# A change to a kernel

A Trainium2 kernel in raw Bass. Each change is traced through the code before it is run; then its result is given, and at the end why.

## The inputs

From the reference program:

~~~python
D_MODEL = 1024
BATCH = 1
SEQ = 256
DEPTH = 2
DEC_BATCH = 8
DEC_SEQ = 8
PAST_LEN = 2048
PAGE_SIZE = 128
BRANCH_W = D_MODEL
N_BRANCH = 3
D_FF = ((8 * D_MODEL // 3 + 127) // 128) * 128
CHUNK = 128
EPS = 1e-6
RET_HEADS = 8
RET_DK = BRANCH_W // RET_HEADS
RET_DV = BRANCH_W // RET_HEADS
RET_GN_EPS = 1e-5
ROPE_BASE = 10000.0
SSM_HEADDIM = 64
SSM_HEADS = BRANCH_W // SSM_HEADDIM
SSM_GROUPS = 2
SSM_STATE = 128
CONV_W = 4
CONV_DIM = BRANCH_W + 2 * SSM_GROUPS * SSM_STATE
RWKV_HEADDIM = 64
RWKV_HEADS = BRANCH_W // RWKV_HEADDIM
LORA_W = 64
LORA_A = 64
LORA_G = 128
RWKV_PROJ = 3 * BRANCH_W + LORA_W + LORA_A + LORA_G
RWKV_GN_EPS = 64e-5
N_MEM = 256
X_HEADS = 4
X_HEAD_DIM = D_MODEL // X_HEADS
RET_PROJ = 4 * BRANCH_W
SSM_PROJ = BRANCH_W + CONV_DIM + SSM_HEADS
GATE_PROJ = N_BRANCH * D_MODEL
PROJ = RET_PROJ + SSM_PROJ + RWKV_PROJ + GATE_PROJ
PROJ_SPLITS = [RET_PROJ, RET_PROJ + SSM_PROJ, RET_PROJ + SSM_PROJ + RWKV_PROJ]
~~~

## The kernel

This version passes the check below. Parts that the changes do not touch are left out, as marked.

~~~python
from contextlib import ExitStack, nullcontext
import math
import numpy as np
import concourse.bass as bass
from concourse import mybir
from concourse.alu_op_type import AluOpType as ALU
F32, F32R = mybir.dt.float32, mybir.dt.float32r
ACT = mybir.ActivationFunctionType
AX_X = mybir.AxisListType.X
P = 128
D = 1024
KT = D // P
L = 2
# ... lines 14 to 18 left out
EPS, RET_EPS, RWKV_EPS = 1e-6, 1e-5, 64e-5
# ... lines 20 to 29 left out
RING = 4
CW = 3 + TP + NS * (3 + SL)
_at = 0
PF = {}
# ... lines 34 to 44 left out
BASE = {}
_n = 0
for _s, _c in SEGS:
    BASE[_s] = _n
    _n += _c
CHUNKS = _n
RAW = ("pad", "pad2", "pad3")
AHEAD = 2
SPLIT = []
# ... lines 54 to 57 left out
FILLS = {"fill_rwkv": 0, "fill_ssd": 20}
FILLED = 40
STAGES = 2
RANK = {_p: _i for _i, _p in enumerate(SPLIT)}
AW = 34952
# ... lines 63 to 65 left out
XSCALE = float(D // NX) ** -0.5
gate_base = {"ffa13": 0, "ffa2": 0, "ffb13": FT, "ffb2": FT}
# ... lines 68 to 83 stand in the diff
    first = -two((s // 2 == t // 2) & (s % 2 == 0) & (t % 2 == 1))
    for pre, own in (("", s >= 0), ("s_", same)):
# ... lines 86 to 123 left out
CONST = {}
_n = 0
_tables = constants()
for _k, _v in _tables.items():
# ... lines 128 to 139 stand in the diff
        return self.hits
class Engine:
    def __init__(self, eng, own):
        self.eng, self.own, self.n = eng, own, 0
    def __call__(self, ins):
        self.n += 1
        ins.then_inc(self.own, 1)
        self.eng.wait_ge(self.own, self.n)
    def mark(self, ins, marks, name):
        value = marks.hit(name)
        ins.then_inc(marks.sem, 1)
        self.eng.wait_ge(marks.sem, value)
    def wait(self, marks, name):
        self.eng.wait_ge(marks.sem, marks.value[name])
    def restart(self):
        self.eng.sem_clear(self.own)
        self.n = 0
NORMS = ["ffa", "mix", "mem", "xattn", "ffb"]
# ... lines 158 to 160 left out
PARTS = range(4)
# ... lines 162 to 266 left out
def build(nc, ins, outs):
    with ExitStack() as ctx:
        def sem(name):
            return ctx.enter_context(nc.semaphore(name))
        ring = ctx.enter_context(nc.sbuf_tensor("ring", [P, RING, D], F32))
        w_high = ctx.enter_context(nc.sbuf_tensor("w_high", [P, AHEAD, D], F32R))
# ... lines 273 to 277 left out
        const = ctx.enter_context(nc.sbuf_tensor("const", [P, NCONST], F32))
# ... lines 279 to 285 left out
        gp = ctx.enter_context(nc.psum_tensor("gemm_banks", [P, RING, 512], F32))
# ... lines 287 to 294 left out
        class Region:
            def __init__(self, at=0, end=AW):
                self.at, self.end = at, end
# ... lines 298 to 311 left out
        def PR(name, i=0, parts=P):
            a, _ = PF[name]
            if isinstance(i, int):
                return par[0:parts, a + i:a + i + 1]
            return par[0:parts, bass.ds(i + a, 1)]
# ... lines 317 to 332 left out
        nroot, ninv = R(T), R(T)
# ... lines 334 to 361 left out
        S = split(flat(mixed)[:, 24 * T:24 * T + KT * C64], KT, C64)
# ... lines 363 to 408 left out
        seg, sco = R(2, 4, P), R(2, 4, P)
# ... lines 410 to 434 left out
        qm23 = R(2, 8, C64)
        otk = R(2, 2 * P)
# ... lines 437 to 451 stand in the diff
                ("shift_stored", 1), ("x_stored", 1), ("x_back", 1), ("ssd_stored", 1), ("ssd_back", 1), ("z_back", 1), ("vg_back", 1), ("gates_back", 2), ("stored", SAVES)]}
        def arrived(eng, layer, name, count=None):
# ... lines 454 to 466 stand in the diff
        n_add = marks("squares_added", ["mix", "mem", "xattn", "ffb", "next"])
        n_root = marks("norm_roots", NORMS)
        n_full = marks("normed", [(t, part) for t in NORMS for part in PARTS])
        high_here = marks("high_parts", [(t, part) for t in PAIRS for part in PARTS])
        low_here = marks("low_parts", [(t, part) for t in PAIRS for part in PARTS])
# ... lines 472 to 475 left out
        rw = {e: marks(f"rwkv_{n}", rwkv_steps(e)) for e, n in (("P", "products"), ("V", "vector"), ("A", "copies"))}
# ... lines 477 to 482 left out
        cv_a = marks("conv_silu", list(range(CB)))
        ss = {e: marks(f"ssd_{n}", ssd_steps(e)) for e, n in (("P", "products"), ("V", "vector"), ("A", "scalar"))}
# ... lines 485 to 492 stand in the diff
                for d in range(step):
                    if d == at_:
                        work(i, c)
                    if whole or start + c + AHEAD + d in RANK:
                        split_chunk(i, unit, start + c + AHEAD + d)
# ... lines 498 to 502 left out
            for c in range(max(n, 0) * unit, count, step):
                turn(0, c, False)
        def gate_bank(c):
            return gp[:, 1 + c % 3, 0:T]
        def fill_bank(seg, c):
# ... lines 508 to 523 stand in the diff
                n = src.shape[-1]
                sp.dma_start(ring[:, slot, 0:n], src[layer, at]).then_inc(w_here[slot], 16)
# ... lines 526 to 532 stand in the diff
                    src, at0 = (ins["w2"], at2) if name in ("ffa2", "ffb2") else (ins["w"], at8)
                    b = BASE[name]
                    if name in RAW:
                        for c in range(b, b + count):
                            sp.wait_ge(chunk_done, c - RING + 1)
                            sp.sem_inc(w_here[c % RING], 16)
                        continue
# ... lines 540 to 547 stand in the diff
                        load(layer, (b + done) % RING, src, at0 + done, b + done - RING + 1)
                        if filled[0][1] == b + done - RING:
                            store(*filled.pop(0))
# ... lines 551 to 557 left out
                    if src is ins["w2"]:
                        at2 += count
                    else:
# ... lines 561 to 584 stand in the diff
                for c in range(AHEAD):
                    weights(0, RING, BASE[seg] + c)
# ... lines 587 to 593 stand in the diff
                pool.wait_ge(psum_free, evacuated["ffa2"])
                first_weights("rwkv")
                pool.memset(bd, 0.0).then_inc(blocks_zeroed, 1)
                pool.wait_ge(n_full.sem, n_full.value[("mix", PARTS[-1])])
                pool.dma_start(lora_w, ins["lora"][l]).then_inc(dma["lora_here"][0], 16)
                pool.dma_start(outs["x"], x).then_inc(dma["x_stored"][0], 16)
                fill("rwkv", AHEAD, RT // 2)
                arrived(pool, l, "x_stored")
                pool.dma_start(conv_s, ins["conv"][l]).then_inc(dma["conv_here"][0], 16)
                fill("rwkv", RT // 2, RT)
                fill("fill_rwkv", 0, AHEAD + 2)
                pool.wait_ge(pre_v.sem, pre_v.value["mixed"])
                pool.dma_start(outs["shift"][l], sh_out).then_inc(dma["shift_stored"][0], 16)
                fill("fill_rwkv", AHEAD + 2, PREP_FILLS + AHEAD)
                for c in range(NCH):
                    for g in GROUPS:
                        pool.wait_ge(rw["V"].sem, rw["V"].value[(c, "done", g)])
                    for b in (2 * c, 2 * c + 1):
                        pool.dma_start(sample_state(b), ins["rwkv"][l, b]).then_inc(dma["rwkv_states_here"][0], 16)
                pool.wait_ge(rw["A"].sem, rw["A"].value[(NCH - 1, "scaled", GROUPS[-1])])
                n += save(outs["p_rwkv"][l], S)
                fill("fill_rwkv", PREP_FILLS + AHEAD, 19)
                pool.wait_ge(rw["V"].sem, rw["V"].value[("updated", KT - 1)])
# ... lines 617 to 621 left out
                pool.sem_inc(rw_saved, 1)
                fill("ssm", AHEAD, 1 + CB)
                fill("fill_ssd", 0, AHEAD)
                for s in range(STAGES):
                    pool.wait_ge(fill_stored[s], 16 * (KT // STAGES))
                pool.wait_ge(hn_v.sem, hn_v.value[("rw", "done")])
                pool.dma_start(z, outs["fill"][:, 0:KT]).then_inc(dma["z_back"][0], 16)
                for b in SAMPLES:
                    pool.dma_start(ssS[:, b], ins["ssm"][l, b]).then_inc(dma["ssd_states_here"][0], 16)
                pool.wait_ge(cv_first.sem, cv_first.value[CB - 1])
# ... lines 632 to 636 left out
                pool.wait_ge(ss["V"].sem, ss["V"].value[(1, "state")])
# ... lines 638 to 651 left out
                pool.wait_ge(rt["V"].sem, rt["V"].value[(1, 1, "out")])
                n += save(outs["p_ret"][l], Sp)
                for j in range(4):
                    if j == 1:
                        for s in range(STAGES):
                            pool.wait_ge(fill_stored[s], 16 * (FILLED // STAGES))
                        pool.wait_ge(hn_v.sem, hn_v.value[("ret", "done")])
                        pool.dma_start(gates[2], outs["fill"][:, 4 * KT:5 * KT]).then_inc(dma["gates_back"][0], 16)
                        arrived(pool, l, "ssd_stored")
                        arrived(pool, l, "x_stored")
                        pool.dma_start(rb_back, outs["ssd"]).then_inc(dma["ssd_back"][0], 16)
                    pool.wait_ge(rt["V"].sem, rt["V"].value[("update", j)])
                    for b in (j, j + 4):
                        n += save(outs["s_ret"][l, b], Sr[:, b])
                pool.dma_start(gates[1], outs["fill"][:, 3 * KT:4 * KT]).then_inc(dma["gates_back"][0], 16)
                arrived(pool, l, "stored", n)
                pool.dma_start(x, outs["x"]).then_inc(dma["x_back"][0], 16)
                pool.dma_start(mem, ins["mem"]).then_inc(dma["mem_here"][0], 16)
                def load_k(b):
                    pool.dma_start(kc[b], ins["kc"][l, b]).then_inc(dma[f"k_here{b}"][0], 16)
                def load_v(b):
                    pool.dma_start(vc[b], ins["vc"][l, b]).then_inc(dma[f"v_here{b}"][0], 16)
                pool.wait_ge(psum_free, evacuated["rwkv_out"])
# ... lines 675 to 678 left out
                pool.wait_ge(psum_free, evacuated["memk"])
                n += save(outs["mk"][l], kT)
                pool.wait_ge(psum_free, evacuated["memv"])
                n += save(outs["mv"][l], vf)
                pool.wait_ge(low_here.sem, low_here.value[("xattn", PARTS[-1])])
# ... lines 684 to 686 left out
                pool.wait_ge(at["P"].sem, at["P"].value[("v", 1)])
                load_k(3)
                load_v(3)
                pool.wait_ge(psum_free, evacuated["xq"])
                load_k(4)
                load_v(4)
                for b in (6, 7):
                    pool.wait_ge(at["P"].sem, at["P"].value[("s", 2 * NX + b - 6)])
                    load_k(b)
                for b in (5, 6, 7):
                    pool.wait_ge(at["P"].sem, at["P"].value[("o", 2 * NX + b - 5)])
# ... lines 698 to 707 stand in the diff
            def projection(seg, n=T, tag=None):
                b, count = BASE[seg], dict(SEGS)[seg]
# ... lines 710 to 716 stand in the diff
                            if k % 2 == 0:
                                need(high_here, (tag, k // 2))
                            mm(dst, w_high[:, slot, w(k)], in_high[:, k, 0:n], start=(k == 0), stop=False)
                        pe.wait_ge(weights_split, c + (RANK[b] + 1))
# ... lines 721 to 726 left out
                        ins_.then_inc(high_used, 1)
                        ins_ = mm(dst, w_low[:, slot, w(KT - 1)], in_high[:, KT - 1, 0:n], start=False, stop=True)
                    else:
# ... lines 730 to 732 left out
                        pe.wait_ge(weights_split, c + (RANK[b] + 1))
                        for k in range(KT):
                            ins_ = mm(dst, w_low[:, slot, w(k)], in_high[:, k, 0:n], start=False, stop=(k == KT - 1))
                            if k == 0:
                                ins_.then_inc(high_used, 1)
                    ins_.then_inc(chunk_done, 3 if seg == "rwkv" and first == "last" else 1)
# ... lines 739 to 751 left out
            def square_sums(seg, sq):
                need(n_add, ADDED[seg])
                mm(mp[:, 0, 0:T], K("ones"), sq[:, 0], start=True, stop=False)
                pe.wait_ge(squared, SQUARED[seg] + KT)
                ins_ = mm(mp[:, 0, 0:T], K("ones"), sq[:, KT - 1], start=False, stop=True)
                if seg == "ffb2":
# ... lines 758 to 764 stand in the diff
                    pe.wait_ge(weights_high, RANK[pos] + 1)
                    if seg == "fill_ssd" or c >= PREP_FILLS:
                        pe.wait_ge(psum_free, RING + pos)
                    elif c < 2:
# ... lines 769 to 775 stand in the diff
                        mm(dst, w_high[:, slot, w], in_low[:, k], start=False, stop=False)
                    pe.wait_ge(weights_split, RANK[pos] + 1)
                    for k in range(KT):
                        w = slice(k * P, (k + 1) * P)
                        ins_ = mm(dst, w_low[:, slot, w], in_high[:, k], start=False, stop=(k == KT - 1))
                        if k == 0:
                            ins_.then_inc(high_used, 1)
                    ins_.then_inc(chunk_done, 1)
                filled[seg] += count
            def fill_evacuated(seg):
                pe.wait_ge(psum_free, RING + BASE[seg] + filled[seg])
            def second_ff(seg):
# ... lines 788 to 794 stand in the diff
                            pe.wait_ge(acts_low, g0 + k + 1)
                        if k == 0 and i >= RING:
                            pe.wait_ge(psum_free, RING + b + 2 * (i - RING + 1))
                        dst, w = gp[:, i % RING, 0:T], slice(j * P, (j + 1) * P)
                        mm(dst, w_high[:, slot, w], act_high[:, k], start=(k == 0), stop=False)
                        mm(dst, w_high[:, slot, w], act_low[:, k], start=False, stop=False)
                    pe.wait_ge(weights_split, RANK[b] + c + 1)
                    for j, i, k in here:
                        dst, w = gp[:, i % RING, 0:T], slice(j * P, (j + 1) * P)
                        ins_ = mm(dst, w_low[:, slot, w], act_high[:, k], start=False, stop=(k == FT - 1))
                        if j == 0:
                            ins_.then_inc(high_used, 1)
                    ins_.then_inc(chunk_done, 3 if c == FT - 1 and seg == "ffa2" else 1)
# ... lines 808 to 811 left out
            def need(m, name):
                pe.wait_ge(m.sem, m.value[name])
# ... lines 814 to 836 left out
            def gate_chunks(start, end):
                for c in range(start, end):
# ... lines 839 to 845 stand in the diff
                        mm(dst, w_high[:, slot, w], in_low[:, k], start=False, stop=False)
                    pe.wait_ge(weights_split, RANK[pos] + 1)
                    for k in range(KT):
                        w = slice(k * P, (k + 1) * P)
                        ins_ = mm(dst, w_low[:, slot, w], in_high[:, k], start=False, stop=(k == KT - 1))
                        if k == 0:
                            ins_.then_inc(high_used, 1)
                    ins_.then_inc(chunk_done, 1)
# ... lines 854 to 1196 left out
            def attention():
# ... lines 1198 to 1253 left out
                                              tile_position=(0, 32 * hd_), skip_group_check=True)
                    hit(ins_, M, (name, u))
# ... lines 1256 to 1268 stand in the diff
                projection("ssm")
                pe.wait_ge(psum_free, evacuated["ssm"])
                pe.sem_inc(chunk_done, 3)
# ... lines 1272 to 1285 left out
                projection("xo", tag="xo")
                square_sums("xo", nsq)
# ... lines 1288 to 1297 stand in the diff
            def rsqrt(root, sums_, inv, m, name):
# ... lines 1299 to 1312 stand in the diff
                if tag != "ffa":
                    act_.wait_ge(chunk_done, BASE[PAIRS[tag]])
                for part in PARTS:
                    if full is not None:
                        need(full, (tag, part))
# ... lines 1318 to 1324 stand in the diff
                    need(n_sum, tag)
                rsqrt(nroot, mp[:, 0, 0:T], ninv, n_root, tag)
            def square(seg, sq, i, evacuations):
                act_.wait_ge(psum_free, RING + BASE[seg] + evacuations)
                f(sq[:, i], x[:, i], ACT.Square).then_inc(squared, 1)
# ... lines 1330 to 1333 left out
            def silus(seg):
                b, g0 = BASE[seg], gate_base[seg]
                def silu(i, c):
                    act_.wait_ge(chunk_done, i * RING + (b + c + 1))
                    f(sil[:, c // 2 % 2, :], gp[:, c % RING, 0:T], ACT.Silu).then_inc(gated, 1)
                    weights(i, RING, b + c + AHEAD)
                    weights(i, RING, b + c + AHEAD + 1)
                    act_.wait_ge(psum_free, i * RING + (RING + b + c + 2))
                    f(act_high[:, i * 2 + c // 2, :], act[:, i * 2 + c // 2, :], ACT.Copy).then_inc(acts_high, 1)
                n = 2 * FT // RING - 1
                with act_.Fori(0, n) as i:
                    for c in range(0, RING, 2):
                        silu(i, c)
                for c in range(n * RING, 2 * FT, 2):
# ... lines 1348 to 1353 stand in the diff
                    for i in range(KT):
# ... lines 1355 to 1362 stand in the diff
                    act_.wait_ge(chunk_done, pos + 1)
                    if i >= STAGES:
                        act_.wait_ge(fill_stored[i % STAGES], 16 * (i // STAGES))
                    f(stage[:, i % STAGES], fill_bank(seg, c), ACT.Copy).then_inc(psum_free, 1)
                    weights(0, RING, pos + AHEAD)
                filled[seg] += count
            def rwkv_columns():
# ... lines 1370 to 1377 left out
                def keys(i):
                    act_.wait_ge(psum_free, RING + b + 3 + i)
# ... lines 1380 to 1382 left out
                for c in range(RT):
                    if c == 2:
                        act_.wait_ge(psum_free, RING + b + 2)
# ... lines 1386 to 1561 left out
            def retention():
                V, A, M = rt["V"], rt["A"], rt["P"]
                arrived(act_, layer, "vg_back")
                act_.wait_ge(psum_free, evacuated["ret"])
# ... lines 1566 to 1579 left out
            def attention():
                V, A, M = at["V"], at["A"], at["P"]
                for name, u in att_steps("A"):
# ... lines 1583 to 1592 left out
                    if name == "t":
                        need(M, ("t", u))
                        if u >= 2:
# ... lines 1596 to 1610 stand in the diff
                rwkv()
                ssm_columns()
# ... lines 1613 to 1632 left out
                act_.wait_ge(psum_free, evacuated["rwkv_out"])
# ... lines 1634 to 1647 left out
                arrived(act_, layer, "stored", SAVES)
                squares("xo", nsq)
# ... lines 1650 to 1665 stand in the diff
                dve.wait_ge(m.sem, m.value[name])
            def scale_all(dst, src, gain, inv, marked=None, m=None):
                for k in range(KT):
                    ins_ = stt(dst[:, k, :], src[:, k, :], PR(gain, k), inv, ALU.mult, ALU.mult)
                    if m is not None and k == KT - 1:
                        V_.mark(ins_, m, marked)
                    elif m is not None:
# ... lines 1673 to 1681 stand in the diff
                    weights(0, RING, BASE[seg] + c)
            def low_parts(tag, src):
                for part in PARTS:
                    g = slice(2 * part, 2 * part + 2)
# ... lines 1686 to 1694 left out
            def evacuate(seg, body, step=1, count=None, start=0, split_chunk=weights):
# ... lines 1696 to 1698 left out
                def work(i, c):
                    dve.wait_ge(chunk_done, i * RING + (b + c + step))
# ... lines 1701 to 1710 left out
            def gated_product(seg):
                b, g0 = BASE[seg], gate_base[seg]
                def product(i, c):
                    j = c // 2 % 2
                    weights(i, RING, b + c + AHEAD)
                    dve.wait_ge(chunk_done, i * RING + (b + c + 2))
                    dve.wait_ge(gated, i * 2 + (g0 + c // 2 + 1))
                    a = act[:, i * 2 + c // 2, :]
                    tt(a, sil[:, j], gp[:, (c + 1) % RING, 0:T], ALU.mult).then_inc(psum_free, 2)
                    weights(i, RING, b + c + AHEAD + 1)
                    dve.wait_ge(acts_high, i * 2 + (g0 + c // 2 + 1))
                    tt(act_low[:, i * 2 + c // 2, :], a, act_high[:, i * 2 + c // 2, :].bitcast(F32), ALU.subtract).then_inc(acts_low, 1)
# ... lines 1723 to 2179 left out
            def attention():
                V, A, M = at["V"], at["A"], at["P"]
                for name, u in att_steps("V"):
# ... lines 2183 to 2200 left out
                    if name == "o" and kind == "s":
                        need(M, ("turn", u))
                        t0_ = TP + 32 * (a // 4)
                        for d in range(2):
# ... lines 2205 to 2217 stand in the diff
                weights(0, RING, BASE["ffa13"])
                low_parts("ffa", h)
                weights(0, RING, BASE["ffa13"] + 1)
# ... lines 2221 to 2226 stand in the diff
                arrived(dve, layer, "shift_here")
                V_(tt(sh_in, sh_in, each(par[:, PF["mu"][0]:PF["mu"][0] + RT], NS), ALU.mult))
# ... lines 2229 to 2231 left out
                dve.wait_ge(psum_free, evacuated["ssm"])
                dve.sem_inc(psum_free, 3)
                ssd()
                dve.wait_ge(weights_split, RANK[BASE["ret"]] + AHEAD)
# ... lines 2236 to 2259 left out
                evacuate_squared("xo", nsq)
                normed("ffb", x, h, ninv)
# ... lines 2262 to 2271 stand in the diff
def _untile(a):
    *lead, p, k, n = a.shape
# ... lines 2274 to 2277 left out
def kernel(**inputs):
# ... lines 2279 to 2299 left out
        src = {"final_norm": lambda: np.tile(g["final_norm"][None], (L, 1)),
               "ssm_d": lambda: np.repeat(g["ssm_d"], 64, axis=1),
               "conv_w": lambda: g["ssm_conv_w"].reshape(L, -1), "conv_b": lambda: g["ssm_conv_b"]}
# ... lines 2303 to 2330 left out
    ins = {k[3:]: nc.dram_tensor(k, v.shape, F32, kind="ExternalInput").ap() for k, v in arrays.items()}
    outs = {k: nc.dram_tensor("out_" + k, v, F32, kind="ExternalOutput").ap() for k, v in shapes.items()}
# ... lines 2333 to 2347 left out
    return tuple(np.ascontiguousarray(r) for r in res)
~~~

## The check

Each version is built for the chip and then run in the instruction-level simulator with its race detector on. The run must end, and the outputs must be finite and agree with the reference within bounds. A version can fail by a data race, a semaphore race, a deadlock, NaN or inf, wrong values, a read of memory that it has not written, or a refusal by the build. The simulator fills memory that was never written with NaN and refuses most reads of bytes that still belong to an earlier tile. The race detector takes semaphore waits and drains, with what follows from them, as order. Queue order serves between TensorE's matmuls and transposes, except in the row-tile case below; on another engine it does not order a compute instruction's write after an earlier compute instruction's read, whatever the distance. It also counts as data races, when nothing orders them, two engines on one PSUM bank and 32-partition quadrant, reads included; two matmuls from different row tiles of one tiling mode into one bank and quadrant; and two Pool instructions in which different Q7 cores both read or both write the same 16 partitions, the cores being counted from each operand's start partition. A wait on an engine's compute instruction covers its earlier compute instructions. Most reads of SBUF or PSUM bytes last written under another tensor's name are refused, padding included.

## Change 1, to the kernel above

~~~diff
--- before.py
+++ after.py
@@ -68,16 +68,16 @@
 def constants():
     c = {}
     i = np.arange(P)
+    c["ones"] = np.ones((P, P))
+    c["eps"] = np.tile([[EPS, RET_EPS, RWKV_EPS, 10 * np.log(2)]], (P, 1))
     c["ident"] = np.eye(P)
     c["ident2"] = np.concatenate([np.eye(64), np.eye(64)])
-    c["ones"] = np.ones((P, P))
     c["bones"] = np.kron(np.eye(2), np.ones((64, 64)))
     pos = np.concatenate([np.arange(TP), np.tile(PAST + np.arange(SL), NS)]).astype(np.float32)
     fr = np.float32(10000.0) ** (-np.arange(64, dtype=np.float32) / np.float32(64))
     ang = (pos[None, :] * fr[:, None].astype(np.float32)).astype(np.float32)
     c["cos"] = np.tile(np.cos(ang), (2, 1))
     c["sin"] = np.concatenate([np.sin(ang), -np.sin(ang)])
-    c["eps"] = np.tile([[EPS, RET_EPS, RWKV_EPS, 10 * np.log(2)]], (P, 1))
     s, t = np.arange(64)[:, None], np.arange(64)[None, :]
     two = lambda m: np.concatenate([m, m]).astype(np.float64)
     same = s // SL == t // SL
@@ -128,12 +128,17 @@
     CONST[_k] = (_n, _v.shape[1])
     _n += _v.shape[1]
 NCONST = _n
+EARLY = CONST["ones"][1] + CONST["eps"][1]
+COUNTS = ["chunk_done", "psum_free", "weights_high", "weights_split", "high_used", "gated", "own_act", "own_dve", "acts_high",
+          "acts_low", "squared", "blocks_zeroed", "rw_saved"]
 class Marks:
-    def __init__(self, sem, names):
-        self.sem = sem
+    def __init__(self, sems, names):
+        self.sems, self.sem = sems, None
         self.value = {n: i + 1 for i, n in enumerate(names)}
         self.hits = 0
         assert len(self.value) == len(names)
+    def begin(self, layer):
+        self.sem, self.hits = self.sems[layer], 0
     def hit(self, name):
         self.hits += 1
         assert self.value[name] == self.hits, (name, self.value[name], self.hits)
@@ -437,15 +442,21 @@
         hsrc["ret"] = ra
         hsq = split(flat(qkvg)[:, 0:KT * T], KT, T)
         hroot = split(flat(qkvg)[:, KT * T:2 * KT * T], KT, T)
-        chunk_done, psum_free = sem("chunk_done"), sem("psum_free")
-        w_here = [sem(f"weights_here{s}") for s in range(RING)]
-        weights_high, weights_split, high_used = sem("weights_high"), sem("weights_split"), sem("high_used")
-        gated, own_act, own_dve = sem("gated"), sem("own_act"), sem("own_dve")
-        acts_high, acts_low = sem("acts_high"), sem("acts_low")
-        x_here = sem("x_here")
-        waits_taken, blocks_zeroed = sem("waits_taken"), sem("blocks_zeroed")
-        rw_saved = sem("rw_saved")
-        fill_stored = [sem(f"fill_stored{s}") for s in range(STAGES)]
+        counts = [{n: sem(f"{n}{l}") for n in COUNTS} for l in range(L)]
+        weights_here = [[sem(f"weights_here{l}_{s}") for s in range(RING)] for l in range(L)]
+        stores_done = [[sem(f"fill_stored{l}_{s}") for s in range(STAGES)] for l in range(L)]
+        chunk_done = psum_free = weights_high = weights_split = high_used = gated = own_act = own_dve = None
+        acts_high = acts_low = squared = blocks_zeroed = rw_saved = w_here = fill_stored = None
+        x_here, early_here, const_here = [sem(f"x_here{part}") for part in PARTS], sem("early_here"), sem("const_here")
+        waits_taken = sem("waits_taken")
+        def begin(l):
+            nonlocal chunk_done, psum_free, weights_high, weights_split, high_used, gated, own_act, own_dve
+            nonlocal acts_high, acts_low, squared, blocks_zeroed, rw_saved, w_here, fill_stored
+            (chunk_done, psum_free, weights_high, weights_split, high_used, gated, own_act, own_dve,
+             acts_high, acts_low, squared, blocks_zeroed, rw_saved) = [counts[l][n] for n in COUNTS]
+            w_here, fill_stored = weights_here[l], stores_done[l]
+            for m in all_marks:
+                m.begin(l)
         dma = {n: (sem(n), 16 * c) for n, c in
                [("par_here", 1), ("shift_here", 1), ("conv_here", 1), ("lora_here", 1), ("rwkv_states_here", NS), ("ssd_states_here", NS),
                 ("ret_states_here", NS), ("rettab_here", 1), ("mem_here", 1), *((f"{kv}_here{b}", 1) for kv in "kv" for b in range(NS)),
@@ -454,13 +465,12 @@
             s, whole = dma[name]
             eng.wait_ge(s, layer * whole + (whole if count is None else 16 * count))
             eng.sem_inc(waits_taken, 1)
-        squared, first_squares, first_added, layer_sums = sem("squared"), sem("first_squares"), sem("first_added"), sem("layer_sums")
+        first_squares, first_added, layer_sums = sem("first_squares"), sem("first_added"), sem("layer_sums")
         final_root, final_inv, final_done = (sem(f"final_{n}") for n in ("root", "inv", "done"))
-        layer_done, next_layer, sp_own, final_out = (sem("layer_done"), sem("next_layer"), sem("sp_own"),
-                                                     sem("final_out"))
+        final_out = sem("final_out")
         all_marks = []
         def marks(name, items):
-            m = Marks(sem(name), items)
+            m = Marks([sem(f"{name}{l}") for l in range(L)], items)
             all_marks.append(m)
             return m
         n_sq, n_sum = marks("norm_squares", ["mem"]), marks("norm_sums", SUMS)
@@ -485,8 +495,6 @@
         rt = {e: marks(f"ret_{n}", ret_steps(e)) for e, n in (("P", "products"), ("V", "vector"), ("A", "scalar"))}
         gate_open = marks("gate_sigmoids", [0, 1, 2])
         at = {e: marks(f"att_{n}", att_steps(e)) for e, n in (("P", "products"), ("V", "vector"), ("A", "scalar"))}
-        layer_sems = ([chunk_done, psum_free, weights_high, weights_split, high_used, gated, acts_high, acts_low, squared, own_act, own_dve] + w_here + [blocks_zeroed, rw_saved] + fill_stored
-                      + [m.sem for m in all_marks])
         evacuated = {s: RING + BASE[s] + c for s, c in SEGS}
         def splits(eng, split_chunk, start, count, work, unit=RING, step=1, at_=0):
             def turn(i, c, whole):
@@ -508,16 +516,21 @@
             if seg == "fill_ssd":
                 return gp[:, RING - 1, 0:T]
             return gp[:, RING - 2 + (c % 2 if c < PREP_FILLS else 0), 0:T]
-        def low_free(eng, i, unit, pos):
+        def low_free(eng, l, i, unit, pos):
             if not isinstance(i, int):
                 eng.wait_ge(chunk_done, i * unit + (pos - AHEAD + 1))
             elif RANK[pos] >= AHEAD:
                 eng.wait_ge(chunk_done, SPLIT[RANK[pos] - AHEAD] + 1)
+            elif l:
+                eng.wait_ge(counts[l - 1]["chunk_done"], SPLIT[RANK[pos] - AHEAD] + 1)
         block = ctx.enter_context(nc.Block())
         @block.sync
         def _(sp):
-            sp.dma_start(x, ins["x"]).then_inc(x_here, 16)
-            sp.dma_start(const[:], ins["const"]).then_inc(x_here, 16)
+            for part in PARTS:
+                g = slice(2 * part, 2 * part + 2)
+                sp.dma_start(x[:, g], ins["x"][:, g]).then_inc(x_here[part], 16)
+                if part == 0:
+                    sp.dma_start(const[:, 0:EARLY], ins["const"][:, 0:EARLY]).then_inc(early_here, 16)
             def load(layer, slot, src, at, wait):
                 if wait is not None:
                     sp.wait_ge(chunk_done, wait)
@@ -526,7 +539,8 @@
             def store(i, pos):
                 sp.wait_ge(psum_free, RING + pos + 1)
                 sp.dma_start(outs["fill"][:, i], stage[:, i % STAGES]).then_inc(fill_stored[i % STAGES], 16)
-            with sp.Fori(0, L) as layer:
+            for layer in range(L):
+                begin(layer)
                 at8 = at2 = 0
                 filled = []
                 for name, count in SEGS:
@@ -540,8 +554,12 @@
                     done = 0
                     if b == 0:
                         for c in range(RING):
+                            if layer:
+                                sp.wait_ge(counts[layer - 1]["chunk_done"], CHUNKS - (CHUNKS - 1 - c) % RING)
                             load(layer, c, src, c, None)
                         done = RING
+                        if layer == 0:
+                            sp.dma_start(const[:, EARLY:], ins["const"][:, EARLY:]).then_inc(const_here, 16)
                     if name in FILLS:
                         filled = [(FILLS[name] + c, b + c) for c in range(count)]
                     while filled and done < count:
@@ -561,24 +579,20 @@
                         at8 += count
                 for s in range(STAGES):
                     sp.wait_ge(fill_stored[s], 16 * (FILLED // STAGES))
-                sp.wait_ge(layer_done, (layer + 1) * 4)
-                sp.sem_inc(sp_own, 1)
-                for s in layer_sems:
-                    sp.sem_clear(s)
-                sp.sem_inc(next_layer, 1)
-        def layer_end(eng, layer):
-            eng.sem_inc(layer_done, 1)
-            eng.wait_ge(next_layer, layer + 1)
-            eng.sem_inc(sp_own, 1)
+            for part in PARTS:
+                g = slice(2 * part, 2 * part + 2)
+                sp.wait_ge(final_done, part + 1)
+                sp.dma_start(outs["y"][:, g], h[:, g]).then_inc(final_out, 16)
+            sp.wait_ge(final_out, 16 * len(PARTS))
         @block.gpsimd
         def _(pool):
             def save(dst, src):
                 pool.dma_start(dst, src).then_inc(dma["stored"][0], 16)
                 return 1
             def weights(i, unit, pos):
-                slot = RANK[pos] % AHEAD
+                slot = (RANK[pos] + l) % AHEAD
                 pool.wait_ge(weights_high, i * unit + (RANK[pos] + 1))
-                low_free(pool, i, unit, pos)
+                low_free(pool, l, i, unit, pos)
                 nc.gpsimd.tensor_tensor(w_low[:, slot], ring[:, pos % RING, 0:D], w_high[:, slot].bitcast(F32),
                                         ALU.subtract).then_inc(weights_split, 1)
             def first_weights(seg):
@@ -587,7 +601,10 @@
             def fill(seg, start, end):
                 for c in range(start, end):
                     weights(0, RING, BASE[seg] + c)
-            with pool.Fori(0, L) as l:
+            for l in range(L):
+                if l:
+                    pool.wait_ge(n_full.sem, n_full.value[("ffb", PARTS[-1])])
+                begin(l)
                 n = 0
                 pool.dma_start(par[:], ins["par"][l]).then_inc(dma["par_here"][0], 16)
                 pool.dma_start(sh_in, ins["shift"][l]).then_inc(dma["shift_here"][0], 16)
@@ -698,10 +715,6 @@
                     load_v(b)
                 arrived(pool, l, "stored", n)
                 arrived(pool, l, "shift_stored")
-                layer_end(pool, l)
-            pool.wait_ge(final_done, 1)
-            pool.dma_start(outs["y"], h).then_inc(final_out, 16)
-            pool.wait_ge(final_out, 16)
         @block.tensor
         def _(pe):
             mm, tr = nc.tensor.matmul, nc.tensor.transpose
@@ -710,7 +723,7 @@
                 def chunk(s, c, first):
                     pe.wait_ge(weights_high, c + (RANK[b] + 1))
                     pe.wait_ge(psum_free, c + (b + 1))
-                    slot, dst = (RANK[b] + s) % AHEAD, gp[:, s, 0:n]
+                    slot, dst = (RANK[b] + s + layer) % AHEAD, gp[:, s, 0:n]
                     w = lambda k: slice(k * P, (k + 1) * P)
                     if first is True and tag:
                         for k in range(KT):
@@ -758,7 +771,6 @@
                     ins_.then_inc(layer_sums, 1)
                 else:
                     hit(ins_, n_sum, ADDED[seg])
-            filled = dict.fromkeys(FILLS, 0)
             def fill(seg, count):
                 for c in range(filled[seg], filled[seg] + count):
                     pos = BASE[seg] + c
@@ -769,7 +781,7 @@
                         pe.wait_ge(psum_free, RING + BASE["rwkv"] + RT - 2)
                     else:
                         pe.wait_ge(psum_free, RING + pos - 1)
-                    slot, dst = RANK[pos] % AHEAD, fill_bank(seg, c)
+                    slot, dst = (RANK[pos] + layer) % AHEAD, fill_bank(seg, c)
                     for k in range(KT):
                         w = slice(k * P, (k + 1) * P)
                         mm(dst, w_high[:, slot, w], in_high[:, k], start=(k == 0), stop=False)
@@ -788,7 +800,7 @@
                 b, g0 = BASE[seg], gate_base[seg]
                 for c in range(FT):
                     pe.wait_ge(weights_high, RANK[b] + c + 1)
-                    slot = (RANK[b] + c) % AHEAD
+                    slot = (RANK[b] + c + layer) % AHEAD
                     here = [(j, *divmod(c * KT + j, FT)) for j in range(KT)]
                     for j, i, k in here:
                         if i == 0:
@@ -839,7 +851,7 @@
                     pos = BASE["gates"] + c
                     pe.wait_ge(weights_high, RANK[pos] + 1)
                     pe.wait_ge(psum_free, RING + (pos - 2 if c >= 3 else BASE["gates"]))
-                    slot, dst = RANK[pos] % AHEAD, gate_bank(c)
+                    slot, dst = (RANK[pos] + layer) % AHEAD, gate_bank(c)
                     for k in range(KT):
                         w = slice(k * P, (k + 1) * P)
                         mm(dst, w_high[:, slot, w], in_high[:, k], start=(k == 0), stop=False)
@@ -1256,13 +1268,17 @@
                 for name, u in att_steps("P"):
                     run(name, u)
                 need(V, ("o", len(UNITS) - 1))
-            pe.wait_ge(x_here, 32)
+            pe.wait_ge(early_here, 16)
             pe.wait_ge(first_added, 3)
             mm(mp[:, 0, 0:T], K("ones"), nsq[:, 0], start=True, stop=False)
             mm(mp[:, 0, 0:T], K("ones"), nsq[:, 1], start=False, stop=True).then_inc(layer_sums, 1)
-            with pe.Fori(0, L) as layer:
+            for layer in range(L):
+                begin(layer)
+                filled = dict.fromkeys(FILLS, 0)
                 projection("ffa13", tag="ffa")
                 pe.wait_ge(psum_free, evacuated["ffa13"])
+                if layer == 0:
+                    pe.wait_ge(const_here, 16)
                 second_ff("ffa2")
                 projection("rwkv", tag="mix")
                 rwkv()
@@ -1288,10 +1304,8 @@
                 projection("ffb13", tag="ffb")
                 pe.wait_ge(psum_free, evacuated["ffb13"])
                 second_ff("ffb2")
-                layer_end(pe, layer)
         @block.scalar
         def _(act_):
-            A_ = Engine(act_, own_act)
             f = nc.scalar.activation
             def need(m, name):
                 act_.wait_ge(m.sem, m.value[name])
@@ -1299,14 +1313,20 @@
                 A_(f(root, sums_, ACT.Ln, bias=K("eps")[:, 0:1], scale=1.0 / D))
                 A_.mark(f(inv, root, ACT.Exp, scale=-0.5), m, name)
             def weights(i, unit, pos):
-                s, slot = pos % RING, RANK[pos] % AHEAD
+                s, slot = pos % RING, (RANK[pos] + layer) % AHEAD
                 act_.wait_ge(w_here[s], i * (16 * unit // RING) + 16 * (pos // RING + 1))
                 if RANK[pos] >= AHEAD:
                     act_.wait_ge(high_used, i * unit + (RANK[pos] - AHEAD + 1))
+                elif layer:
+                    act_.wait_ge(counts[layer - 1]["high_used"], len(SPLIT) - AHEAD + RANK[pos] + 1)
                 f(w_high[:, slot], ring[:, s, 0:D], ACT.Copy).then_inc(weights_high, 1)
             def first_weights(seg):
                 for c in range(AHEAD):
                     weights(0, RING, BASE[seg] + c)
+            def next_weights():
+                act_.wait_ge(weights_here[layer + 1][0], 16)
+                act_.wait_ge(high_used, len(SPLIT) - AHEAD + 1)
+                f(w_high[:, (layer + 1) % AHEAD], ring[:, 0, 0:D], ACT.Copy).then_inc(counts[layer + 1]["weights_high"], 1)
             def stream(seg, work=lambda i, c: None, step=1):
                 splits(act_, weights, BASE[seg], dict(SEGS)[seg], work, RING, step)
             def high_parts(tag, src, full=None):
@@ -1318,7 +1338,8 @@
                     g = slice(2 * part, 2 * part + 2)
                     A_.mark(f(in_high[:, g, 0:src.shape[-1]], src[:, g], ACT.Copy), high_here, (tag, part))
             def norm(tag):
-                nc.scalar.preload_act_table_set("natural_log_exp_and_others")
+                if tag != "ffa":
+                    nc.scalar.preload_act_table_set("natural_log_exp_and_others")
                 if tag == "ffa":
                     act_.wait_ge(layer_sums, layer + 1)
                 else:
@@ -1348,6 +1369,8 @@
                     silu(0, c)
                 act_.wait_ge(gated, g0 + FT)
                 second = {"ffa13": "ffa2", "ffb13": "ffb2"}[seg]
+                if seg == "ffb13":
+                    nc.scalar.preload_act_table_set("natural_log_exp_and_others")
                 for c in range(FT):
                     if c + AHEAD < FT:
                         weights(0, RING, BASE[second] + c + AHEAD)
@@ -1355,8 +1378,9 @@
                         if (FT * i + FT - 1) // KT == c:
                             if i == KT - 1 and seg == "ffa13":
                                 first_weights("rwkv")
+                            if i == KT - 1 and seg == "ffb13" and layer + 1 < L:
+                                next_weights()
                             square(second, nsq, i, 2 * (i + 1) if i < KT - 1 else FT + (2 if seg == "ffa13" else 0))
-            filled = dict.fromkeys(FILLS, 0)
             def fill(seg, count):
                 for c in range(filled[seg], filled[seg] + count):
                     i, pos = FILLS[seg] + c, BASE[seg] + c
@@ -1596,15 +1620,22 @@
                             need(M, ("o", u - 2))
                         A_.mark(f(probT[:, u % 2], bank(2 + u % 2)[:, 0:2 * P].rearrange("p (a b) -> p a b", b=P), ACT.Copy),
                                 A, ("t", u))
-            act_.wait_ge(x_here, 32)
+            nc.scalar.preload_act_table_set("natural_log_exp_and_others")
             for part in PARTS:
+                act_.wait_ge(x_here[part], 16)
                 f(nsq[:, 2 * part:2 * part + 2], x[:, 2 * part:2 * part + 2], ACT.Square).then_inc(first_squares, 1)
-            with act_.Fori(0, L) as layer:
+            act_.wait_ge(early_here, 16)
+            for layer in range(L):
+                begin(layer)
+                A_, filled = Engine(act_, own_act), dict.fromkeys(FILLS, 0)
                 norm("ffa")
-                weights(0, RING, BASE["ffa13"])
+                if layer == 0:
+                    weights(0, RING, BASE["ffa13"])
                 high_parts("ffa", h, n_full)
                 weights(0, RING, BASE["ffa13"] + 1)
                 silus("ffa13")
+                if layer == 0:
+                    act_.wait_ge(const_here, 16)
                 norm("mix")
                 high_parts("mix", h, n_full)
                 rwkv_columns()
@@ -1650,16 +1681,12 @@
                 norm("ffb")
                 high_parts("ffb", h, n_full)
                 silus("ffb13")
-                act_.wait_ge(psum_free, evacuated["ffb2"])
-                layer_end(act_, layer)
-                A_.n = 0
             act_.wait_ge(layer_sums, L + 1)
             f(nroot, mp[:, 0, 0:T], ACT.Ln, bias=K("eps")[:, 0:1], scale=1.0 / D).then_inc(final_root, 1)
             act_.wait_ge(final_root, 1)
             f(ninv, nroot, ACT.Exp, scale=-0.5).then_inc(final_inv, 1)
         @block.vector
         def _(dve):
-            V_ = Engine(dve, own_dve)
             tt, ts, stt = nc.vector.tensor_tensor, nc.vector.tensor_scalar, nc.vector.scalar_tensor_tensor
             copy = nc.vector.tensor_copy
             def need(m, name):
@@ -1673,9 +1700,9 @@
                         V_(ins_)
                 return ins_
             def weights(i, unit, pos):
-                slot = RANK[pos] % AHEAD
+                slot = (RANK[pos] + layer) % AHEAD
                 dve.wait_ge(weights_high, i * unit + (RANK[pos] + 1))
-                low_free(dve, i, unit, pos)
+                low_free(dve, layer, i, unit, pos)
                 tt(w_low[:, slot], ring[:, pos % RING, 0:D], w_high[:, slot].bitcast(F32), ALU.subtract).then_inc(weights_split, 1)
             def first_weights(seg):
                 for c in range(AHEAD):
@@ -2205,13 +2232,14 @@
                             ins_ = copy(ao[:, d:8:2, t0_:t0_ + 32],
                                         bank(4 + a // 4)[:, d * P:(d + 1) * P].rearrange("p (a b) -> p a b", b=32))
                             V_(ins_) if d == 0 else V_.mark(ins_, V, ("o", u))
-            dve.wait_ge(x_here, 32)
             for part in range(1, 4):
                 dve.wait_ge(first_squares, part + 1)
                 ins_ = tt(nsq[:, 0:2], nsq[:, 0:2], nsq[:, 2 * part:2 * part + 2], ALU.add)
                 ins_.then_inc(first_added, 1)
                 dve.wait_ge(first_added, part)
-            with dve.Fori(0, L) as layer:
+            for layer in range(L):
+                begin(layer)
+                V_ = Engine(dve, own_dve)
                 dve.sem_inc(psum_free, RING)
                 arrived(dve, layer, "par_here")
                 normed("ffa", x, h, ninv)
@@ -2221,6 +2249,8 @@
                 V_(ts(omu[:], par[:, PF["mu"][0]:PF["mu"][0] + RT], -1.0, 1.0, ALU.mult, ALU.add))
                 V_(ts(one_less[:], par[:, PF["k_a"][0]:PF["k_a"][0] + KT], -1.0, 1.0, ALU.mult, ALU.add))
                 gated_product("ffa13")
+                if layer == 0:
+                    dve.wait_ge(const_here, 16)
                 second_ff("ffa2")
                 normed("mix", x, h, ninv)
                 low_parts("mix", h)
@@ -2262,10 +2292,11 @@
                 low_parts("ffb", h)
                 gated_product("ffb13")
                 second_ff("ffb2")
-                layer_end(dve, layer)
-                V_.n = 0
             dve.wait_ge(final_inv, 1)
-            scale_all(h, x, "final_norm", ninv).then_inc(final_done, 1)
+            for k in range(KT):
+                ins_ = stt(h[:, k], x[:, k], PR("final_norm", k), ninv, ALU.mult, ALU.mult)
+                if k % 2:
+                    ins_.then_inc(final_done, 1)
 def _tiles(a):
     *lead, f, n = a.shape
     return np.ascontiguousarray(np.swapaxes(a.reshape(*lead, f // P, P, n), -3, -2))
~~~

### Trace

1. Diff inventory, in order.
- `constants()`: `ones` and `eps` become the first keys, so they fill const columns 0..131.
- `EARLY` = 132, a `COUNTS` list of 13 names, and `Marks` with one semaphore per layer plus `begin`.
- Semaphores become per layer. `x_here` splits in four, `early_here` and `const_here` appear, and `layer_done`, `next_layer`, `sp_own` and `layer_sems` go.
- `low_free` gains the layer and a cross-layer wait.
- SP: x in four DMAs, const in two, a Python loop over layers, ring loads that wait on the previous layer, and the y store in four parts.
- Pool: its loop waits for `n_full` ("ffb", last part), uses slot `(RANK + l) % AHEAD`, and loses the y store.
- PE: slots gain `+ layer`; it waits on `early_here` and `const_here`.
- ACT: `next_weights`, table preloads moved, `A_` made per layer, and the `evacuated["ffb2"]` wait removed.
- DVE: the x wait is removed, `V_` is per layer, and the final scale is marked per pair.

2. Are there enough semaphores? Counts 26, weights 8, fill 4, x/early/const/waits_taken 7. The dma table has 9 loads, 16 k/v and 9 others = 34. First, layer and final ones add 7, giving 86. Printed marks come to about 20, and the cut lines name a few more; even 40 marks doubled give 166. The Trainium skill's overview page gives 256 per core, of which some are reserved. Names such as `x_here0` and `k_here0` do not collide.

3. Const tables. K("ones") and K("eps") are read first, by PE and ACT, after `early_here` 16. The remainder is loaded after the first four ring loads. PE waits `const_here` before `second_ff("ffa2")`, DVE after `gated_product`, ACT after `silus("ffa13")`. DVE before that point runs `normed`, `weights`, `low_parts`, `omu`, `one_less` and `gated_product`, none of which reads const. The Pool reaches `bd` and later only after `evacuated["ffa2"]`, which lies behind DVE's wait. No early read of the late columns is visible.

4. x. ACT waits `x_here[part]` 16 before each Square. DVE lost its wait; it waits `first_squares` up to 4, and part 3's square follows ACT's wait on `x_here[3]`. DVE's first read of x in `normed` is therefore ordered after all four loads. First sums: PE waits `first_added` 3, then reads nsq 0 and 1.

5. Slot parity. Layer 1 rank 0 uses slot 1. Which rank used slot 1 last? `next_weights` waits `high_used >= len(SPLIT) - 1`, covering ranks up to len-2. That is right only if len(SPLIT) is odd, since len-2 must be odd. Segment sizes: ffa13 44, ffa2 22, rwkv 26, fills 20 and 20, ssm 13 (`1 + CB`, CB = 12), and the rest, multiples of 8 plus 44 and 22. Only 13 is odd and the raw pads are not in SPLIT as far as the ranks indicate, so the length is odd. Lines 54 to 57 are cut, so SPLIT is inferred. Rank 1 in layer 1 uses slot 0, last held by rank len-1 (even), and waits `high_used >= len`. Both agree.

6. Low halves. `low_free` at rank 0 of layer 1 waits chunk_done of layer 0 for `SPLIT[-2] + 1`, and at rank 1 for `SPLIT[-1] + 1`. These are the same ranks as in step 5. In a Fori the unit is 4, so parity holds for every trip, and pos is at least 2, where ordinary waits apply.

7. Ring. Slot c in layer 1 waits `CHUNKS - (CHUNKS-1-c) % 4`, which is the last position p with p % 4 = c, plus 1. PE increments chunk_done for p after `weights_split`, so ACT and DVE/Pool reads of that slot are over. Raw pads are covered by the increments of 3.

8. Can `next_weights` deadlock? For i = 7, (154+21)//8 = 21, the last c. ACT blocks there until SP has loaded slot 0, which needs PE at one of the last four chunks. High weights for chunks 20 and 21 were issued at c = 18 and 19. DVE's evacuations need squares only up to nsq 6, issued at c = 19 (i = 6: 153//8). SP first waits for the layer's fill stores, long complete. No cycle forms. The increment goes to layer 1's `weights_high` as value 1, and ACT skips pos 0 in layer 1 to match.

9. Does `dve.sem_inc(psum_free, RING)` open banks too early? A sequencer increment by itself does not wait for its engine's earlier compute. PE's first layer 1 matmul also needs `high_here` ("ffa", 0), hence `n_full`, `n_root` and `layer_sums` 2. That sum needs `squared`, and ACT's last square waits `RING + BASE + FT`, the last evacuation. The banks are free by then, which also covers the `evacuated["ffb2"]` wait removed from ACT.

10. `high_parts("ffa")` has no chunk wait. ACT has passed `layer_sums >= 2`, a PE increment after all ffb2 matmuls, and the tensor-engine page says matmuls complete in program order. in_high, act_high, w_high and nsq reads are over. DVE's in_low, act_low and h writes follow `n_root`, thus the same point. ninv was read by DVE's ffb norm, which precedes the sum.

11. par and sh_in. The Pool's layer 1 loads wait for layer 0's `n_full` ("ffb", last part), DVE's last par reads; earlier ACT and PE uses precede that norm through the roots. The data semaphores still accumulate as `layer * whole`. Layer 0's waits on them lie before ffb, so a later increment is ordered after them. sh_in's location is cut, but the same load already ran beside ffa work, which uses the buffers of ffb.

12. Stage slots in layer 1 have no fill_stored wait for i < 2. SP passed all layer 0 fill_stored waits before its layer 1 loads, and ACT consumes those loads first. `outs["fill"]` rereads were consumed in layer 0 before ffb.

13. Closures. `begin` rebinds nonlocals at each engine's loop start and resets hits. The Pool takes its wait on the old semaphore before `begin(l)`. `A_`, `V_`, `filled`, `layer` and `l` are enclosing locals read late.

14. End. DVE increments `final_done` at k = 1, 3, 5, 7; SP waits part + 1 and stores two rows of h; a wait covers the even k. PR("final_norm") comes from layer 1's par. ACT's Ln and Exp wait for `layer_sums` 3 and `final_root`. The preload before ffb's squares affects only the table; Square and Copy are cheap fillers in every set, while the final Ln and Exp belong to this one.

15. Weighing: nothing fails on the printed lines. The riskiest access is the layer 1 write into w_high slot 1 during ffb2, closed by `act_.wait_ge(high_used, len(SPLIT) - AHEAD + 1)` given an odd SPLIT. Remaining risk sits in cut lines. The forecast is a pass.

Verdict before the run: it passes the check (chance of passing: 84 in 100).

### Result

The version passed the check. It also gave the right result on a Trainium2 chip.

## Why change 1 passed

A near version failed with a data race:

~~~text
RaceCondition: Single-core race (core 0)
WRITE(ring) without proper synchronization with prior op READ(ring) which is Activation instruction #816, but this WRITE is only synchronized with Activation instructions through #813. The current op is SDMA packets on HWDGE queue of SP (qSPDynamicHW) engines 0,1,2,3,4,5,6,7,8,9,10,11,12,13,14,15 (#345 on engine 0).
Prior Instruction I-21364 : ACT Activation wait:S[high_used0]>=296 out=[dt.float32r@w_high_set+1024:[[2048, 128], [1, 1024]]] in=[dt.float32@ring_set:[[4096, 128], [1, 1024]], 0, 1, 0] func=ActivationFunctionType.Copy  update:S[weights_high0]++1
[cut]
~~~

From that version to this one (the hunks that bear on the fault; 7 others are left out):

~~~diff
--- before.py
+++ after.py
@@ -556,5 +556,5 @@
                         for c in range(RING):
                             if layer:
-                                sp.wait_ge(counts[layer - 1]["chunk_done"], CHUNKS - RING + c + 1)
+                                sp.wait_ge(counts[layer - 1]["chunk_done"], CHUNKS - (CHUNKS - 1 - c) % RING)
                             load(layer, c, src, c, None)
                         done = RING
@@ -1327,5 +1327,5 @@
                 act_.wait_ge(weights_here[layer + 1][0], 16)
                 act_.wait_ge(high_used, len(SPLIT) - AHEAD + 1)
-                f(w_high[:, 0], ring[:, 0, 0:D], ACT.Copy).then_inc(counts[layer + 1]["weights_high"], 1)
+                f(w_high[:, (layer + 1) % AHEAD], ring[:, 0, 0:D], ACT.Copy).then_inc(counts[layer + 1]["weights_high"], 1)
             def stream(seg, work=lambda i, c: None, step=1):
                 splits(act_, weights, BASE[seg], dict(SEGS)[seg], work, RING, step)
~~~

The easiest break is layer 1 reloading the ring while layer 0's last chunks still read it. SP's guard is `CHUNKS - (CHUNKS - 1 - c) % RING`, which is p + 1 for the last position p with p % RING = c. PE raises `chunk_done` for p only after `weights_split`, hence after the high copy and the low subtraction have read that ring slot.

The near version waited for `CHUNKS - RING + c + 1`, correct only if CHUNKS is a multiple of 4. The message names an ACT copy from ring slot 0 into `w_high_set+1024` (slot 1), waiting `high_used0 >= 296`: rank 297. With the odd SPLIT length that the new parity implies, there are 299 ranks, so rank 297 sits at CHUNKS - 2, and CHUNKS leaves 2 modulo 4. The old wait for slot 0 was CHUNKS - 3, two short; the new one gives CHUNKS - 1.

The near version's `w_high[:, 0]` looks like a second fault (not run): its wait, `high_used` 298, covers ranks to 297, while rank 298 held slot 0. `(layer + 1) % AHEAD` picks slot 1, whose last user is rank 297.

The deciding rule is the checker's need for a semaphore order between a compute instruction's read and a later DMA write issued by another engine; it comes from the message.

The trace in hindsight. The forecast was right. Step 7 decided it: it derived the last position of each residue instead of assuming a multiple of 4. Steps 5 and 6 closed the slot parity. Step 5 took an odd SPLIT length from partly unprinted sizes; the message's rank 297 in slot 1 fits 299. Step 8's claim about DVE needing squares only up to nsq 6, the mark count in step 2 and the location of `sh_in` in step 11 rest on left-out lines. The simulator run settles the doubts about deadlock, parity and early reads for the checker; the correct result on the chip is a separate observation.

To carry over. When a rolling buffer continues from one unrolled layer into the next with fresh counters, compute each slot's last user from the total count modulo the number of slots, for the ring and for the split halves separately, and compare it with the cross-layer wait.
